# A change to a kernel

A Trainium2 kernel in Tile. Each change is traced through the code before it is run; then its result is given, and at the end why.

## The inputs

From the reference program:

~~~python
D_MODEL = 2048
BATCH = 1
SEQ = 512
DEPTH = 1
CTX_LEN = 256
GRID_W = 64
D_MIX = D_MODEL
D_FOURIER = D_MIX // 4
N_FGROUPS = 4
FG_DIM = D_FOURIER // N_FGROUPS
D_SSD = D_MIX - D_FOURIER
SSD_HEAD_DIM = 64
SSD_HEADS = D_SSD // SSD_HEAD_DIM
SSD_GROUPS = 4
HEADS_PER_GROUP = SSD_HEADS // SSD_GROUPS
D_STATE = 128
D_CONV = 5
CONV_DIM = D_SSD + 2 * SSD_GROUPS * D_STATE
CHUNK = 128
D_IN_PROJ = D_FOURIER + D_SSD + CONV_DIM + 2 * SSD_HEADS
D_FF = 4 * D_MODEL
EPS = 1e-6
kernel_name = 'hybrid_fnet_ssd_dit_trunk'
_drawn_inputs = setup_inputs
def setup_inputs(seed: int = 0) -> dict:
    key = jax.random.key(seed)
    ks = jax.random.split(key, 24)
    f32 = jnp.float32
    nrm = lambda k, shape, s: jax.random.normal(k, shape, f32) * s
    u_dt = jax.random.uniform(ks[12], (DEPTH, 2, SSD_HEADS), f32)
    dt0 = jnp.exp(u_dt * (np.log(0.1) - np.log(0.001)) + np.log(0.001)).astype(f32)
    dt_bias = dt0 + jnp.log(-jnp.expm1(-dt0))
    return {
        'x': nrm(ks[0], (BATCH, SEQ, D_MODEL), 1.0),
        'c': nrm(ks[1], (BATCH, D_MODEL), 1.0),
        'ctx': nrm(ks[2], (BATCH, CTX_LEN, D_MODEL), 1.0),
        'c_ctx': nrm(ks[3], (D_MODEL,), 1.0),
        'w_ada': nrm(ks[4], (DEPTH, D_MODEL, 6 * D_MODEL), 0.5 * D_MODEL ** -0.5),
        'b_ada': nrm(ks[5], (DEPTH, 6 * D_MODEL), 0.02),
        'g_mix': 1.0 + nrm(ks[6], (DEPTH, D_MODEL), 0.02),
        'w_in': nrm(ks[7], (DEPTH, D_MODEL, D_IN_PROJ), D_MODEL ** -0.5),
        'conv_w': nrm(ks[8], (DEPTH, D_CONV, CONV_DIM), D_CONV ** -0.5),
        'conv_b': nrm(ks[9], (DEPTH, CONV_DIM), 0.02),
        'dt_bias': dt_bias,
        'a_log': jnp.log(jax.random.uniform(ks[10], (DEPTH, 2, SSD_HEADS), f32, 1.0, 16.0)),
        'd_skip': 1.0 + nrm(ks[11], (DEPTH, SSD_HEADS), 0.1),
        'g_ssd_norm': 1.0 + nrm(ks[13], (DEPTH, D_SSD), 0.02),
        'w_fourier': nrm(ks[14], (DEPTH, N_FGROUPS, FG_DIM, FG_DIM), FG_DIM ** -0.5),
        'w_out': nrm(ks[15], (DEPTH, D_MIX, D_MODEL), D_MIX ** -0.5),
        'g_mlp': 1.0 + nrm(ks[16], (DEPTH, D_MODEL), 0.02),
        'w_mlp1': nrm(ks[17], (DEPTH, D_MODEL, D_FF), D_MODEL ** -0.5),
        'w_mlp2': nrm(ks[18], (DEPTH, D_FF, D_MODEL), D_FF ** -0.5),
        'g_final': 1.0 + nrm(ks[19], (D_MODEL,), 0.02),
    }
def setup_inputs(seed=0):
    import zlib
    import numpy as np
    out = dict(_drawn_inputs(seed))
    spreads = {}
    factors = {'ctx': 5.314,
     'c_ctx': 5.732,
     'g_mix': 7.429,
     'conv_b': 7.465,
     'd_skip': 35.752,
     'g_ssd_norm': 23.375,
     'g_mlp': 6.397,
     'g_final': 8.479}
    for name, (base, spread) in spreads.items():
        noise = np.random.default_rng([zlib.crc32(name.encode()), seed]).standard_normal(out[name].shape)
        drawn = base * np.exp(spread * noise) if base else spread * noise
        out[name] = __import__('jax').numpy.asarray(drawn.astype(out[name].dtype))
    for name, factor in factors.items():
        out[name] = (out[name] * factor).astype(out[name].dtype)
    return out
~~~

## The kernel

This version passes the check below.

~~~python
from contextlib import ExitStack
import concourse.bass as bass
import concourse.tile as tile
from concourse import mybir
from concourse._compat import with_exitstack
F32 = mybir.dt.float32
F32R = mybir.dt.float32r
AF = mybir.ActivationFunctionType
ALU = mybir.AluOpType
PSUM = bass.MemoryType.PSUM
DRAM = bass.MemoryType.DRAM
P = 128
D = 2048
KT = D // P
L = 512
LC = 256
NCH = L // P
NCC = LC // P
NG = 4
HG = 6
NH = NG * HG
FF = 8192
FC = 8
NFC = FF // P // FC
EPS = 1e-6
HALF = 1024
NL = L // 2 + 1
SLAB_IN = 944
NZ0 = 3
KNAT = 16
NSB = 15
BGS = 2
NBG = 4
NBZ = 8
SHARED = [(16 + k, 0) for k in range(2, 14)]
NZ1 = 9
N1S = 6
V_BADA = 0
V_GMIX = 96
V_GMLP = 112
V_GFIN = 128
V_GSSD = 144
V_DSK = 156
V_CW = 168
V_CB = 268
V_DTB = 288
V_N = 289
T_Z, T_X, T_B, T_C = 0, 12, 24, 28
@with_exitstack
def tile_hybrid_trunk(ctx, tc, xT, ctxT, cvec, ccol, vec, alog, w_ada, w_adr, w_ins, w_zs, w_in, w_dt, w_f, w_o, w_1s, w_1, w_2,
                      cst, sel_d, dft, cw_d, out):
    nc = tc.nc
    v = nc.vector
    s = nc.scalar
    te = nc.tensor
    const = ctx.enter_context(tc.tile_pool(name="const", bufs=1))
    big = ctx.enter_context(tc.tile_pool(name="big", bufs=16))
    dram = ctx.enter_context(tc.tile_pool(name="dram", bufs=1, space=DRAM))
    psa = ctx.enter_context(tc.tile_pool(name="psa", bufs=3, space=PSUM))
    psb = ctx.enter_context(tc.tile_pool(name="psb", bufs=5, space=PSUM))
    w_stack = ExitStack()
    pools = {}
    def open_weights(nraw, nsplit):
        pools["wp"] = w_stack.enter_context(tc.tile_pool(name="wp", bufs=nraw))
        pools["ws"] = w_stack.enter_context(tc.tile_pool(name="ws", bufs=nsplit))
    def acc(n=L):
        return psa.tile([P, L], F32, name="acc")[:, :n]
    def bank():
        return psb.tile([P, 512], F32, name="bank")
    def raw_tile():
        return pools["wp"].tile([P, HALF], F32, name="wraw")
    def load_split(src, n, b=None):
        with tc.high_priority():
            raw = raw_tile()[:, :n]
            hi = pools["ws"].tile([P, HALF], F32R, name="whi")[:, :n]
            lo = pools["ws"].tile([P, HALF], F32R, name="wlo")[:, :n]
            rv = raw if b is None else raw.rearrange("p (a b) -> p a b", b=b)
            nc.sync.dma_start(out=rv, in_=src)
            s.copy(hi, raw)
            v.tensor_sub(lo, raw, hi.bitcast(F32))
        if b is None:
            return hi, lo
        return hi.rearrange("p (a b) -> p a b", b=b), lo.rearrange("p (a b) -> p a b", b=b)
    def mm3(ps, a, b, first, last):
        te.matmul(ps, a[0], b[0], start=first, stop=False)
        te.matmul(ps, a[1], b[0], start=False, stop=False)
        te.matmul(ps, a[0], b[1], start=False, stop=last)
    def product(ps, src, x, cuts=(8, 16)):
        k0 = 0
        nk = len(x)
        for k1 in cuts:
            w = load_split(src[:, k0:k1], (k1 - k0) * src.shape[2], src.shape[2])
            for k in range(k0, k1):
                mm3(ps, (w[0][:, k - k0], w[1][:, k - k0]), x[k], k == 0, k == nk - 1)
            k0 = k1
    def big_pair():
        return big.tile([P, L], F32R, name="bh"), big.tile([P, L], F32R, name="bl")
    vt = const.tile([P, V_N], F32, name="vt")
    nc.sync.dma_start(out=vt, in_=vec)
    cstt = const.tile([P, 5, P], F32, name="cstt")
    ident, k_gt, k_lt, k_le, k_ge = (cstt[:, i] for i in range(5))
    ones = const.tile([P, P], F32, name="ones")
    v.memset(ones, 1.0)
    eps = const.tile([P, 1], F32, name="eps")
    v.memset(eps, EPS)
    mod = const.tile([P, 96], F32, name="mod")
    modc = const.tile([P, 32], F32, name="modc")
    part, partc = mod[:, 32:64], mod[:, 64:96]
    s1 = const.tile([P, KT], F32, name="s1")
    s1c = const.tile([P, KT], F32, name="s1c")
    s2 = const.tile([P, KT], F32, name="s2")
    cs = const.tile([P, KT], F32, name="cs")
    rstd_c = const.tile([P, LC], F32, name="rstd_c")
    def vcol(i):
        return vt[:, i:i + 1]
    def both_tables():
        return tc.keep_in_program_order(s.preload_act_table_set("natural_log_exp_and_others"))
    def issue_behind(ins, first):
        tc.add_manual_dep(ins.ins, first.ins.name,
                          mybir.DependencyInfo(mybir.DependencyClass.NoSync, mybir.DependencyReason.DATA),
                          reason="table set")
    def rstd_of(dst, ps, n, inv, pool, tags=("rs_m", "rs_t")):
        m = pool.tile([P, L], F32, name=tags[0])[:, :n]
        t = pool.tile([P, L], F32, name=tags[1])[:, :n]
        tables = both_tables()
        issue_behind(s.activation(t, ps, AF.Ln, bias=eps, scale=inv), tables)
        v.tensor_scalar(m, ps, inv, EPS, ALU.mult, ALU.add)
        s.activation(dst, t, AF.Exp, scale=-0.5)
        v.tensor_mul(t, dst, dst)
        v.scalar_tensor_tensor(t, m, -0.5, t, ALU.mult, ALU.mult)
        v.scalar_tensor_tensor(dst, t, 1.5, dst, ALU.add, ALU.mult)
    def modulate(hi, lo, src, rstd, scale, shift, tmp):
        v.scalar_tensor_tensor(tmp, src, scale, rstd, ALU.mult, ALU.mult)
        s.activation(hi, tmp, AF.Identity, bias=shift)
        v.scalar_tensor_tensor(lo, tmp, shift, hi.bitcast(F32), ALU.add, ALU.subtract)
    def ada_half(ch, hf, *sums):
        a = ara.tile([P, HALF], F32, name="araw")
        nc.sync.dma_start(out=a, in_=w_ada[ch, :, hf * HALF:(hf + 1) * HALF])
        for i, (dst, half, cond) in enumerate(sums):
            o = a if i == len(sums) - 1 else pools["ws"].tile([P, HALF], F32R, name="whi").bitcast(F32)
            first, last = vcol(V_BADA + ch), half[:, ch:ch + 1]
            v.tensor_tensor_reduce(o, a, cond[:, hf * HALF:(hf + 1) * HALF], 1.0, last if hf else first,
                                   ALU.mult, ALU.add, dst[:, ch:ch + 1] if hf else last)
    def spread(dst, i):
        for h in range(2):
            row = ara.tile([P, HALF], F32, name="araw")[:1]
            nc.sync.dma_start(out=row, in_=cvec[i:i + 1, h * HALF:(h + 1) * HALF])
            for j in range(2):
                ps = bank()
                te.matmul(ps, ones[:1], row[:, j * L:(j + 1) * L], start=True, stop=True)
                s.activation(dst[:, h * HALF + j * L:h * HALF + (j + 1) * L], ps, AF.Silu)
    def ada_rest(ci, pool, pool1):
        held = {}
        def step(k2):
            if k2 == 0:
                held["a"] = pool1.tile([P, 512], F32, name="adacc")
            a = held["a"]
            w = pool.tile([P, 2, 512], F32, name="araw")
            nc.sync.dma_start(out=w, in_=w_adr[ci - 8, k2])
            for j in range(2):
                k = 2 * k2 + j
                if k == 0:
                    v.tensor_scalar(a, w[:, j], cs[:, 0:1], None, ALU.mult)
                else:
                    v.scalar_tensor_tensor(a, w[:, j], cs[:, k:k + 1], a, ALU.mult, ALU.add)
            if k2 == 7:
                pt = bank()
                for j in range(4):
                    te.matmul(pt[:, 2 * j:2 * j + 2], a[:, j * P:(j + 1) * P], ones[:, 0:2], start=True, stop=True)
                sl = slice(ci * 4, ci * 4 + 4)
                v.tensor_add(mod[:, sl], pt[:, 0:8].rearrange("p (a b) -> p a b", b=2)[:, :, 0], vt[:, sl])
        return [lambda k2=k2: step(k2) for k2 in range(8)]
    smp_stack = ExitStack()
    smp = smp_stack.enter_context(tc.tile_pool(name="smp", bufs=1, side="right"))
    dt = smp.tile([P, 6, 2 * NH], F32, name="dt")
    dta = smp.tile([P, 6, 2 * NH], F32, name="dta")
    sdt = smp.tile([P, 6, 2 * NH], F32, name="sdt")
    dec = smp.tile([P, 6, 2 * NH], F32, name="dec")
    na = smp.tile([P, 2 * NH], F32, name="na")
    preh = smp.tile([56, L], F32R, name="preh")
    prel = smp.tile([56, L], F32R, name="prel")
    sel = smp.tile([56, 12, P], F32R, name="sel")
    open_weights(3, 2)
    ada_stack = ExitStack()
    ara1 = ada_stack.enter_context(tc.tile_pool(name="ara1", bufs=1))
    ara = ada_stack.enter_context(tc.tile_pool(name="ara", bufs=6))
    ccl = ara1.tile([P, 2 * HALF], F32, name="ccl")
    z_d = [dram.tile([P, L], F32, name=f"z{i}") for i in range(NZ1)]
    u_d = [dram.tile([P, L], F32, name=f"u{i}") for i in range(4)]
    y_d = [dram.tile([P, L], F32, name=f"y{i}") for i in range(13)]
    h_d = [[dram.tile([P, HG * 64], F32, name=f"h{d}{g}") for g in range(NG)] for d in range(2)]
    def dt_finish(ps, n, c0, pool, tags=("dtr", "dts")):
        r = pool.tile([48, L], F32, name=tags[0])[:, :n]
        s.activation(r, ps, AF.Identity, bias=vt[:48, V_DTB:V_DTB + 1])
        pt = bank()
        m = n // P
        w = m * 48
        for c in range(m):
            te.transpose(pt[:, c * 48:(c + 1) * 48], r[:, c * P:(c + 1) * P], ident[:48, :48])
        tmp = pool.tile([P, 4, NCH * 48], F32, name=tags[1])
        y, e, q, p = (tmp[:, i, :w] for i in range(4))
        v.tensor_copy(y, pt[:, :w])
        v.scalar_tensor_tensor(e, y, -1.0, y, ALU.mult, ALU.max)
        s.activation(e, e, AF.Exp, scale=-1.0)
        v.tensor_scalar(q, e, 2.0, None, ALU.add)
        v.reciprocal(q, q)
        v.tensor_mul(e, e, q)
        v.tensor_mul(q, e, e)
        v.tensor_scalar(p, q, 1.0 / 15, None, ALU.mult)
        for i in (13, 11, 9, 7, 5, 3):
            v.scalar_tensor_tensor(p, p, 1.0 / i, q, ALU.add, ALU.mult)
        v.scalar_tensor_tensor(p, p, 1.0, e, ALU.add, ALU.mult)
        v.tensor_scalar(y, y, 0.0, None, ALU.max)
        sl = slice(c0, c0 + m)
        def flat(t):
            return t[:, sl].rearrange("p a b -> p (a b)")
        v.scalar_tensor_tensor(flat(dt), p, 2.0, y, ALU.mult, ALU.add)
        v.tensor_mul(dta[:, sl], dt[:, sl], na.unsqueeze(1).broadcast_to([P, m, 48]))
        pd = bank()
        for c in range(m):
            te.matmul(pd[:, c * 48:c * 48 + 24], k_gt, dta[:, c0 + c, 0:24], start=True, stop=True)
            te.matmul(pd[:, c * 48 + 24:c * 48 + 48], k_lt, dta[:, c0 + c, 24:48], start=True, stop=True)
        s.activation(flat(sdt), pd[:, :w], AF.Exp)
        v.tensor_mul(sdt[:, sl], sdt[:, sl], dt[:, sl])
        pe = bank()
        te.matmul(pe[:, :w], ones, flat(dta), start=True, stop=True)
        s.activation(flat(dec), pe[:, :w], AF.Exp)
    todo = []
    def background(n):
        for _ in range(min(n, len(todo))):
            todo.pop(0)()
    def ctx_pair(i):
        def sums():
            ks = slice(2 * i, 2 * i + 2)
            v.scalar_tensor_tensor(s1c[:, ks], modc[:, 16 + 2 * i:18 + 2 * i], 1.0,
                                   vt[:, V_GMIX + 2 * i:V_GMIX + 2 * i + 2], ALU.add, ALU.mult)
        todo.extend([lambda ch=ch, hf=hf: ada_half(ch, hf, (modc, partc, ccl))
                     for ch in (16 + 2 * i, 17 + 2 * i, 2 * i, 2 * i + 1) for hf in range(2)
                     if (ch, hf) not in SHARED])
        todo.append(sums)
    for i in range(8):
        ctx_pair(i)
    xs_h = []
    with tc.tile_pool(name="st", bufs=1, side="right") as st, tc.tile_pool(name="st2", bufs=2, side="right") as st2, \
            tc.tile_pool(name="st4", bufs=3, side="right") as st4:
        cl = st.tile([P, 2 * HALF], F32, name="cl")
        xr = st.tile([P, KT, L], F32, name="xr")
        def ada_k(k):
            for ch in (16 + k, k):
                for hf in range(2):
                    if (ch, hf) in SHARED:
                        ada_half(ch, hf, (mod, part, cl), (modc, partc, ccl))
                    else:
                        ada_half(ch, hf, (mod, part, cl))
            v.scalar_tensor_tensor(s1[:, k:k + 1], mod[:, 16 + k:17 + k], 1.0, vcol(V_GMIX + k), ALU.add, ALU.mult)
        spread(cl, 0)
        nc.sync.dma_start(out=cs, in_=ccol)
        for h in range(8):
            sl = slice(h * 2, h * 2 + 2)
            nc.sync.dma_start(out=xr[:, sl], in_=xT[:, sl])
        s.activation(cs, cs, AF.Silu)
        qs = None
        for h in range(8):
            q = ara.tile([P, HALF], F32, name="araw")
            s.activation(q, xr[:, h * 2:h * 2 + 2].rearrange("p a b -> p (a b)"), AF.Square)
            if qs is not None:
                v.tensor_add(q, qs, q)
            qs = q
        ps = bank()
        for h in range(2):
            te.matmul(ps, ones, qs[:, h * L:(h + 1) * L], start=h == 0, stop=h == 1)
        rstd = st.tile([P, L], F32, name="rstd")
        rstd_of(rstd, ps, L, 1.0 / D, st2, ("sq", "sr"))
        spread(ccl, 1)
        ada_k(0)
        accs = [acc() for _ in range(3)] + [bank() for _ in range(5)]
        widths = [P, P, P, P, 48, P, P, P]
        for k in range(KT):
            if k < KNAT:
                w = raw_tile()[:, :SLAB_IN]
                nc.sync.dma_start(out=w, in_=w_ins[k])
            else:
                w = load_split(w_ins[k], SLAB_IN)
            if k == 1:
                nc.sync.dma_start(out=cstt, in_=cst)
                nc.sync.dma_start(out=na, in_=alog)
            hi, lo = big_pair()
            xs_h.append((hi, lo))
            tmp = st4.tile([P, L], F32, name="mtmp")
            v.tensor_mul(xr[:, k], xr[:, k], rstd)
            s.activation(tmp, xr[:, k], AF.Identity, bias=mod[:, k:k + 1], scale=s1[:, k:k + 1])
            s.copy(hi, tmp)
            o = 0
            for a, n in zip(accs, widths):
                if k < KNAT:
                    te.matmul(a[:n], w[:, o:o + n], tmp, start=k == 0, stop=k == KT - 1)
                else:
                    mm3(a[:n], (w[0][:, o:o + n], w[1][:, o:o + n]), (hi, lo), k == 0, k == KT - 1)
                o += n
            if k + 1 < KT:
                ada_k(k + 1)
            v.tensor_sub(lo, tmp, hi.bitcast(F32))
        xm = xs_h
        background(6)
        for i in range(4):
            u = st2.tile([P, L], F32, name="sr")
            v.tensor_copy(u, accs[i])
            nc.gpsimd.dma_start(out=u_d[i], in_=u)
        for i in range(NZ0):
            z = st2.tile([P, L], F32, name="sq")
            s.activation(z, accs[5 + i], AF.Silu)
            nc.gpsimd.dma_start(out=z_d[i], in_=z)
        s.activation(na, na, AF.Exp)
        v.tensor_scalar(na, na, -1.0, None, ALU.mult)
        dt_finish(accs[4][:48], L, 0, st)
        pp = bank()
        for c in range(NCH):
            te.matmul(pp[:24, c * P:(c + 1) * P], dta[:, c, 0:NH], k_le, start=True, stop=True)
            te.matmul(pp[32:56, c * P:(c + 1) * P], dta[:, c, NH:2 * NH], k_ge, start=True, stop=True)
        for b in (0, 32):
            s.copy(preh[b:b + 24], pp[b:b + 24, :])
            v.tensor_sub(prel[b:b + 24], pp[b:b + 24, :], preh[b:b + 24].bitcast(F32))
    gp_stack = ExitStack()
    gp1 = gp_stack.enter_context(tc.tile_pool(name="gp1", bufs=1, side="right"))
    gp2 = gp_stack.enter_context(tc.tile_pool(name="gp2", bufs=2, side="right"))
    zp_stack = ExitStack()
    zp = zp_stack.enter_context(tc.tile_pool(name="zp", bufs=2, side="right"))
    def ctx_stats():
        ps = bank()[:, :LC]
        for k4 in range(4):
            r = ara.tile([P, HALF], F32, name="araw").rearrange("p (a b) -> p a b", b=LC)
            nc.sync.dma_start(out=r, in_=ctxT[:, k4 * 4:k4 * 4 + 4])
            for j in range(4):
                k = k4 * 4 + j
                q = zp.tile([P, L], F32, name="zs")[:, :LC]
                s.activation(q, r[:, j], AF.Square)
                te.matmul(ps, ones, q, start=k == 0, stop=k == KT - 1)
        rstd_of(rstd_c, ps, LC, 1.0 / D, zp, ("zs", "zs"))
    def ctx_mod(i):
        r = ctp.tile([P, HALF], F32, name="cr").rearrange("p (a b) -> p a b", b=LC)
        nc.sync.dma_start(out=r, in_=ctxT[:, 4 * i:4 * i + 4])
        for j in range(4):
            k = 4 * i + j
            tmp = ctp.tile([P, LC], F32, name="ct")
            modulate(cmh[k], cml[k], r[:, j], rstd_c, s1c[:, k:k + 1], modc[:, k:k + 1], tmp)
    def z_tile(i, pool, name):
        ps = acc()
        product(ps, w_in[T_Z + i], xm)
        z = pool.tile([P, L], F32, name=name)
        s.activation(z, ps, AF.Silu)
        return z
    def z_spill(i):
        nc.gpsimd.dma_start(out=z_d[i], in_=z_tile(i, zp, "zs"))
    def fourier(g, fp, fp2, tb, cw, wf):
        u = fp2.tile([P, L], F32, name="fu")
        nc.gpsimd.dma_start(out=u, in_=u_d[g])
        pg = bank()
        for j in range(2):
            te.matmul(pg[:, j * P:(j + 1) * P], cw[:, j], wf[:, g], start=True, stop=True)
        gg = fp2.tile([P, 2 * P], F32, name="gg")
        s.copy(gg, pg[:, :2 * P])
        vv = fp2.tile([P, NCH, 2 * P], F32, name="vv")
        for c2 in range(2):
            pv = bank()
            for c in range(2):
                te.matmul(pv[:, c * 256:(c + 1) * 256], u[:, (c2 * 2 + c) * P:(c2 * 2 + c + 1) * P], gg,
                          start=True, stop=True)
            s.copy(vv[:, c2 * 2:c2 * 2 + 2], pv.rearrange("p (a b) -> p a b", b=256))
        pf = [bank()[:, :NL] for _ in range(2)]
        for j in range(2):
            for c in range(NCH):
                te.matmul(pf[j], vv[:, c, j * P:(j + 1) * P], tb[:, j * 4 + c], start=c == 0, stop=c == NCH - 1)
        a = fp2.tile([P, NL], F32, name="fa")
        s.copy(a, pf[0])
        f = fp2.tile([P, L], F32, name="ff")
        v.tensor_add(f[:, 0:NL], a, pf[1])
        v.tensor_sub(f[:, L - 1:NL - 1:-1], a[:, 1:L - NL + 1], pf[1][:, 1:L - NL + 1])
        nc.gpsimd.dma_start(out=y_d[g], in_=f)
    def conv(ps, t, row, o, raw):
        s.copy(raw, ps)
        ps = raw
        s.activation(o, ps, AF.Identity, bias=vcol(V_CB + t), scale=vcol(V_CW + t * 5 + 2))
        ar = o.rearrange("p (r c) -> p r c", c=row)
        pr = ps.rearrange("p (r c) -> p r c", c=row)
        for j in (0, 1, 3, 4):
            off = j - 2
            if off < 0:
                o_, i_ = ar[:, :, -off:], pr[:, :, :row + off]
            else:
                o_, i_ = ar[:, :, :row - off], pr[:, :, off:]
            v.scalar_tensor_tensor(o_, i_, vcol(V_CW + t * 5 + j), o_, ALU.mult, ALU.add)
        s.activation(o, o, AF.Silu)
    def to_tok(src, n, dst):
        pt = bank()
        for c in range(n // P):
            te.transpose(pt[:, c * P:(c + 1) * P], src[:, c * P:(c + 1) * P], ident)
        s.copy(dst, pt[:, :n].rearrange("p (c q) -> p c q", q=P))
    def lat_group(g, nbg, extra=None):
        def proj(t, o):
            ps = acc()
            product(ps, w_in[t], xm)
            conv(ps, t - T_X, 64, o, gp2.tile([P, L], F32, name="cvr"))
            background(nbg)
            return o
        bT = proj(T_B + g, gp1.tile([P, L], F32, name="bT"))
        b_tok = gp2.tile([P, NCH, P], F32, name="b_tok")
        to_tok(bT, L, b_tok)
        if extra:
            extra()
        x_tok = gp2.tile([P, NCH, HG * 64], F32, name="x_tok")
        xs_ = []
        for i in range(3):
            o = proj(T_X + g * 3 + i, gp2.tile([P, L], F32, name=f"xT{i}"))
            to_tok(o, L, x_tok[:, :, i * P:(i + 1) * P])
            xs_.append(o)
        cT = proj(T_C + g, gp2.tile([P, L], F32, name="cT"))
        return bT, b_tok, cT, xs_, x_tok
    with tc.tile_pool(name="fp", bufs=1, side="right") as fp, tc.tile_pool(name="fp2", bufs=1, side="right") as fp2:
        tb = fp.tile([P, 8, NL], F32, name="tb")
        cw = fp.tile([P, 2, P], F32, name="cw")
        wf = fp.tile([P, 4, P], F32, name="wf")
        nc.gpsimd.dma_start(out=cw, in_=cw_d)
        nc.gpsimd.dma_start(out=wf, in_=w_f)
        nc.gpsimd.dma_start(out=tb, in_=dft)
        nxt = lat_group(0, NBG, ctx_stats)
        for h in range(2):
            selr = raw_tile()[:56, :6 * P].rearrange("p (a b) -> p a b", b=P)
            nc.sync.dma_start(out=selr, in_=sel_d[:, h * 6:h * 6 + 6])
            s.copy(sel[:, h * 6:h * 6 + 6], selr)
        for g in range(4):
            fourier(g, fp, fp2, tb, cw, wf)
            z_spill(NZ0 + g)
            background(NBZ)
    background(len(todo))
    ada_stack.close()
    cm_stack = ExitStack()
    cmp_ = cm_stack.enter_context(tc.tile_pool(name="cmp", bufs=1))
    cmh = [cmp_.tile([P, LC], F32R, name=f"cmh{k}") for k in range(KT)]
    cml = [cmp_.tile([P, LC], F32R, name=f"cml{k}") for k in range(KT)]
    cm = list(zip(cmh, cml))
    ctp = zp_stack.enter_context(tc.tile_pool(name="ctp", bufs=3, side="right"))
    for i in range(4):
        if NZ0 + 4 + i < NZ1:
            z_spill(NZ0 + 4 + i)
        ctx_mod(i)
    zp_stack.close()
    cp_stack = ExitStack()
    cp = cp_stack.enter_context(tc.tile_pool(name="cp", bufs=1, side="right"))
    cp2 = cp_stack.enter_context(tc.tile_pool(name="cp2", bufs=2, side="right"))
    bgp = cp_stack.enter_context(tc.tile_pool(name="bgp", bufs=2, side="right"))
    bgp1 = cp_stack.enter_context(tc.tile_pool(name="bgp1", bufs=1, side="right"))
    for ci in range(8, 12):
        todo.extend(ada_rest(ci, bgp, bgp1))
    ps = acc(LC)[:48]
    product(ps, w_dt, cm)
    dt_finish(ps, LC, NCH, cp, ("cxs", "cx_tok"))
    for g in range(NG):
        b_tok = cp.tile([P, NCC, P], F32, name="cb_tok")
        x_tok = cp.tile([P, NCC, HG * 64], F32, name="cx_tok")
        for i in range(4):
            t = T_B + g if i == 0 else T_X + g * 3 + i - 1
            ps = acc(LC)
            product(ps, w_in[t], cm)
            o = cp2.tile([P, 2 * LC], F32, name="cva")
            conv(ps, t - T_X, LC, o[:, :LC], o[:, LC:])
            to_tok(o[:, :LC], LC, b_tok if i == 0 else x_tok[:, :, (i - 1) * P:i * P])
            background(2)
        for d in range(2):
            hsl = slice(d * NH + g * HG, d * NH + (g + 1) * HG)
            xs = cp.tile([P, NCC, HG, 64], F32, name="cxs")
            v.tensor_mul(xs, x_tok.rearrange("p c (h q) -> p c h q", q=64),
                         sdt[:, NCH:, hsl].unsqueeze(3).broadcast_to([P, NCC, HG, 64]))
            c0, c1 = (0, 1) if d == 0 else (1, 0)
            st_ps = [bank()[:, :HG * 64] for _ in range(2)]
            for c in (c0, c1):
                te.matmul(st_ps[c], b_tok[:, c], xs[:, c].rearrange("p h q -> p (h q)"), start=True, stop=True)
            h = cp.tile([P, HG, 64], F32, name="ch")
            v.tensor_mul(h, st_ps[c0].rearrange("p (h q) -> p h q", q=64),
                         dec[:, NCH + c1, hsl].unsqueeze(2).broadcast_to([P, HG, 64]))
            hf_ = h.rearrange("p h q -> p (h q)")
            v.tensor_add(hf_, hf_, st_ps[c1])
            nc.gpsimd.dma_start(out=h_d[d][g], in_=hf_)
    background(len(todo))
    cp_stack.close()
    cm_stack.close()
    sp_stack = ExitStack()
    sp = sp_stack.enter_context(tc.tile_pool(name="sp", bufs=1, side="right"))
    sp2 = sp_stack.enter_context(tc.tile_pool(name="sp2", bufs=2, side="right"))
    sbg = sp_stack.enter_context(tc.tile_pool(name="sbg", bufs=2, side="right"))
    sbg1 = sp_stack.enter_context(tc.tile_pool(name="sbg1", bufs=1, side="right"))
    for ci in range(12, NSB):
        todo.extend(ada_rest(ci, sbg, sbg1))
    def gate(i, u, z, qa):
        v.tensor_mul(u, u, z)
        if i == 0:
            s.activation(qa, u, AF.Square)
        else:
            q = sp2.tile([P, L], F32, name="ee")
            s.activation(q, u, AF.Square)
            v.tensor_add(qa, qa, q)
    def z_last():
        accs = [acc() for _ in range(3)]
        for k2 in range(8):
            w = load_split(w_zs[k2], 768, 384)
            for j in range(2):
                k = 2 * k2 + j
                for i in range(3):
                    sl = slice(i * P, (i + 1) * P)
                    mm3(accs[i], (w[0][:, j, sl], w[1][:, j, sl]), xm[k], k == 0, k == KT - 1)
        return accs
    def scan_group(g, bT, b_tok, cT, xT_, x_tok):
        pc = bank()
        for c in range(NCH):
            sl = slice(c * P, (c + 1) * P)
            te.matmul(pc[:, sl], bT[:, sl], cT[:, sl], start=True, stop=True)
        cbu = sp.tile([P, NCH, P], F32, name="cbu")
        cbl = sp.tile([P, NCH, P], F32, name="cbl")
        pcv = pc.rearrange("p (c q) -> p c q", q=P)
        v.tensor_mul(cbu, pcv, k_le.unsqueeze(1).broadcast_to([P, NCH, P]))
        v.tensor_mul(cbl, pcv, k_ge.unsqueeze(1).broadcast_to([P, NCH, P]))
        hg = sp.tile([P, 2, HG * 64], F32, name="hg")
        for d in range(2):
            nc.gpsimd.dma_start(out=hg[:, d], in_=h_d[d][g])
        qa = sp.tile([P, L], F32, name="qa")
        for i in range(3):
            h0 = g * HG + 2 * i
            hsl = [slice(d * NH + h0, d * NH + h0 + 2) for d in range(2)]
            xt = x_tok[:, :, i * P:(i + 1) * P].rearrange("p c (h q) -> p c h q", q=64)
            hs, xd = [], []
            for d in range(2):
                xs = sp.tile([P, NCH, 2, 64], F32, name="xs")
                v.tensor_mul(xs, xt, sdt[:, :NCH, hsl[d]].unsqueeze(3).broadcast_to([P, NCH, 2, 64]))
                pst = bank()
                order = list(range(NCH)) if d == 0 else list(range(NCH - 1, -1, -1))
                for c in order[:-1]:
                    te.matmul(pst[:, c * P:(c + 1) * P], b_tok[:, c], xs[:, c].rearrange("p h q -> p (h q)"),
                              start=True, stop=True)
                ht = sp.tile([P, NCH, P], F32, name=f"hs{d}")
                prev = hg[:, d, i * P:(i + 1) * P]
                lst = [None] * NCH
                lst[order[0]] = prev
                for c, cn in zip(order[:-1], order[1:]):
                    for hh in range(2):
                        q = slice(hh * 64, hh * 64 + 64)
                        v.scalar_tensor_tensor(ht[:, cn, q], prev[:, q], dec[:, c, hsl[d].start + hh:hsl[d].start + hh + 1],
                                               pst[:, c * P + hh * 64:c * P + hh * 64 + 64], ALU.mult, ALU.add)
                    prev = ht[:, cn]
                    lst[cn] = prev
                hs.append(lst)
                x_d = sp.tile([P, NCH, 2, 64], F32, name=f"xd{d}")
                v.tensor_mul(x_d, xt, dt[:, :NCH, hsl[d]].unsqueeze(3).broadcast_to([P, NCH, 2, 64]))
                xd.append(x_d)
            py = bank()
            for hf in range(2):
                cs = slice(2 * hf, 2 * hf + 2)
                rr = []
                for d in range(2):
                    if True:
                        r = sp2.tile([P, 2, 2, P], F32, name=f"r{d}")
                        v.tensor_mul(r, dta[:, cs, hsl[d]].unsqueeze(3).broadcast_to([P, 2, 2, P]),
                                     (k_le if d == 0 else k_ge).unsqueeze(1).unsqueeze(1).broadcast_to([P, 2, 2, P]))
                        rr.append(r.rearrange("p a b c -> p (a b c)"))
                sg = bank()
                for n in range(2):
                    te.matmul(sg, cstt[:, 1 + n], rr[n], start=n == 0, stop=n == 1)
                e = sp.tile([P, 2, 2, P], F32, name="e")
                s.activation(e.rearrange("p a b c -> p (a b c)"), sg, AF.Exp)
                ms = []
                for d in range(2):
                    m = sp.tile([P, 2, 2, P], F32, name=f"m{d}")
                    v.tensor_mul(m, e, (cbu if d == 0 else cbl)[:, cs].unsqueeze(2).broadcast_to([P, 2, 2, P]))
                    ms.append(m)
                for cc in range(2):
                    c = 2 * hf + cc
                    for hh in range(2):
                        for d in range(2):
                            te.matmul(py[hh * 64:hh * 64 + 64, c * P:(c + 1) * P], xd[d][:, c, hh], ms[d][:, cc, hh],
                                      start=c == 0 and d == 0, stop=c == NCH - 1 and d == 1)
            u = xT_[i]
            v.scalar_tensor_tensor(u, u, vcol(V_DSK + g * 3 + i), py, ALU.mult, ALU.add)
            for d in range(2):
                pb = bank()
                b = 32 * d
                te.matmul(pb, sel[b:b + 24, g * 3 + i], preh[b:b + 24], start=True, stop=False)
                te.matmul(pb, sel[b:b + 24, g * 3 + i], prel[b:b + 24], start=False, stop=True)
                ee = sp2.tile([P, L], F32, name="ee")
                s.activation(ee, pb, AF.Exp)
                po = bank()
                for c in range(NCH):
                    sl = slice(c * P, (c + 1) * P)
                    te.matmul(po[:, sl], hs[d][c], cT[:, sl], start=True, stop=True)
                v.tensor_mul(ee, po, ee)
                v.tensor_add(u, u, ee)
            if g < NG - 1:
                z = sp2.tile([P, L], F32, name="zt")
                nc.gpsimd.dma_start(out=z, in_=z_d[g * 3 + i])
                gate(i, u, z, qa)
            background(BGS)
        if g == NG - 1:
            background(len(todo))
            accs = z_last()
            between()
            for i in range(3):
                z = sp2.tile([P, L], F32, name="zt")
                s.activation(z, accs[i], AF.Silu)
                gate(i, xT_[i], z, qa)
        pn = bank()
        te.matmul(pn, ones, qa, start=True, stop=True)
        r = sp.tile([P, L], F32, name="xd0")
        rstd_of(r, pn, L, 1.0 / (HG * 64), sp2, ("ee", "zt"))
        for i in range(3):
            v.scalar_tensor_tensor(xT_[i], xT_[i], vcol(V_GSSD + g * 3 + i), r, ALU.mult, ALU.mult)
            if g < NG - 1:
                nc.gpsimd.dma_start(out=y_d[4 + g * 3 + i], in_=xT_[i])
        return xT_
    def cat_split(src):
        hi, lo = big_pair()
        s.copy(hi, src)
        v.tensor_sub(lo, src, hi.bitcast(F32))
        return hi, lo
    cat = []
    def between():
        for k in range(13):
            r = gp2.tile([P, L], F32, name="cvr")
            nc.gpsimd.dma_start(out=r, in_=y_d[k])
            cat.append(cat_split(r))
    for g in range(NG):
        cur = nxt
        ys = scan_group(g, *cur)
        if g + 1 < NG:
            nxt = lat_group(g + 1, 0)
    background(len(todo))
    for i in range(3):
        cat.append(cat_split(ys[i]))
    first = []
    for j in range(3):
        ps = acc()
        first.append(ps)
        k0 = 0
        for k1 in (8, 13):
            w = load_split(w_o[j][:, k0:k1], (k1 - k0) * P, P)
            for k in range(k0, k1):
                mm3(ps, (w[0][:, k - k0], w[1][:, k - k0]), cat[k], k == 0, False)
            k0 = k1
    sp_stack.close()
    gp_stack.close()
    smp_stack.close()
    xp = ctx.enter_context(tc.tile_pool(name="xp", bufs=1, side="right"))
    xp2 = ctx.enter_context(tc.tile_pool(name="xp2", bufs=2, side="right"))
    x2 = [xp.tile([P, L], F32, name=f"x2_{j}") for j in range(KT)]
    a1 = xp.tile([P, L], F32, name="nacc")
    g2_stack = ExitStack()
    g2p = g2_stack.enter_context(tc.tile_pool(name="g2", bufs=3, side="right"))
    for ci in range(NSB, 24):
        todo.extend(ada_rest(ci, g2p, g2p))
    def sumsq(accum, k):
        if k == 0:
            s.activation(accum, x2[k], AF.Square)
        else:
            q = xp2.tile([P, L], F32, name="nq")
            s.activation(q, x2[k], AF.Square)
            v.tensor_add(accum, accum, q)
    for j in range(KT):
        nc.sync.dma_start(out=x2[j], in_=xT[:, j])
        if j < 3:
            ps = first[j]
            w = load_split(w_o[j][:, 13:16], 3 * P, P)
            for k in range(13, KT):
                mm3(ps, (w[0][:, k - 13], w[1][:, k - 13]), cat[k], False, k == KT - 1)
        else:
            ps = acc()
            product(ps, w_o[j], cat)
        v.scalar_tensor_tensor(x2[j], ps, mod[:, 32 + j:33 + j], x2[j], ALU.mult, ALU.add)
        sumsq(a1, j)
        background((21 - NSB) // 2)
    v.scalar_tensor_tensor(s2, mod[:, 64:80], 1.0, vt[:, V_GMLP:V_GMLP + KT], ALU.add, ALU.mult)
    def norm(accum):
        ps = bank()
        te.matmul(ps, ones, accum, start=True, stop=True)
        r = xp.tile([P, L], F32, name="nr")
        rstd_of(r, ps, L, 1.0 / D, xp2, ("nq", "nt"))
        return r
    r = norm(a1)
    x3 = []
    accs = [acc() for _ in range(3)] + [bank() for _ in range(N1S - 3)]
    for k in range(KT):
        hi, lo = big_pair()
        x3.append((hi, lo))
        tmp = xp2.tile([P, L], F32, name="nq")
        modulate(hi, lo, x2[k], r, s2[:, k:k + 1], mod[:, 48 + k:49 + k], tmp)
        w = load_split(w_1s[k], N1S * P)
        for i in range(N1S):
            mm3(accs[i], (w[0][:, i * P:(i + 1) * P], w[1][:, i * P:(i + 1) * P]), (hi, lo), k == 0, k == KT - 1)
    hp_stack = ExitStack()
    hp = hp_stack.enter_context(tc.tile_pool(name="hp", bufs=10, side="right"))
    def hidden(ps):
        rl = xp2.tile([P, L], F32, name="rl")
        s.activation(rl, ps, AF.Relu)
        v.tensor_mul(rl, rl, rl)
        hi = hp.tile([P, L], F32R, name="hh")
        lo = hp.tile([P, L], F32R, name="hl")
        s.copy(hi, rl)
        v.tensor_sub(lo, rl, hi.bitcast(F32))
        return hi, lo
    a2 = a1
    for fc in range(NFC):
        hh = []
        for i in range(FC):
            t = fc * FC + i
            if t < N1S:
                ps = accs[t]
            else:
                ps = acc()
                product(ps, w_1[t - N1S], x3)
            hh.append(hidden(ps))
            background(4)
        for j in range(KT):
            ps = acc()
            w = load_split(w_2[fc, j], FC * P, P)
            for k in range(FC):
                mm3(ps, (w[0][:, k], w[1][:, k]), hh[k], k == 0, k == FC - 1)
            v.scalar_tensor_tensor(x2[j], ps, mod[:, 80 + j:81 + j], x2[j], ALU.mult, ALU.add)
            if fc == NFC - 1:
                sumsq(a2, j)
    r = norm(a2)
    for k in range(KT):
        v.scalar_tensor_tensor(x2[k], x2[k], vcol(V_GFIN + k), r, ALU.mult, ALU.mult)
        (nc.sync if k % 2 else nc.scalar).dma_start(out=out[k * P:(k + 1) * P], in_=x2[k])
    hp_stack.close()
    g2_stack.close()
    w_stack.close()
def _loaded(nc, dst, src):
    nc.sync.dma_start(out=dst, in_=src)
    return dst
def kernel(**inputs):
    import numpy as np
    import concourse.bacc as _bacc
    from concourse.bass_utils import run_bass_kernel_spmd as _run
    g = {k: np.asarray(a) for k, a in inputs.items()}
    f = np.float32
    def cols(a):
        return np.ascontiguousarray(a.reshape(-1, P).T)
    def ptile(a, n):
        k = a.shape[0] // P
        return np.ascontiguousarray(a.reshape(k, P, a.shape[1] // n, n).transpose(2, 1, 0, 3))
    xT = np.ascontiguousarray(g['x'][0].T.reshape(KT, P, L).transpose(1, 0, 2))
    ctxT = np.ascontiguousarray(g['ctx'][0].T.reshape(KT, P, LC).transpose(1, 0, 2))
    cvec = np.stack([g['c'][0], g['c_ctx']])
    cw = np.ascontiguousarray(g['conv_w'][0].T.reshape(20, P, 5).transpose(1, 0, 2).reshape(P, 100))
    dtb = np.zeros((P, 1), f)
    dtb[:48, 0] = g['dt_bias'][0].reshape(48)
    vec = np.concatenate([cols(g['b_ada'][0]), cols(g['g_mix'][0]), cols(g['g_mlp'][0]), cols(g['g_final']),
                          cols(g['g_ssd_norm'][0]), cols(np.repeat(g['d_skip'][0], 64)), cw, cols(g['conv_b'][0]),
                          dtb], 1)
    alog = np.ascontiguousarray(np.broadcast_to(g['a_log'][0].reshape(1, 48), (P, 48)))
    ccol = np.ascontiguousarray(g['c'][0].reshape(KT, P).T)
    w_ada = np.ascontiguousarray(g['w_ada'][0][:, :2 * D].T).reshape(32, P, D)
    w_adr = np.ascontiguousarray(g['w_ada'][0][:, 2 * D:].reshape(8, 2, P, 16, 512).transpose(3, 0, 2, 1, 4))
    wi = g['w_in'][0]
    w_ins = np.ascontiguousarray(np.concatenate([wi[:, 0:512], wi[:, 4608:4656], wi[:, 512:512 + NZ0 * P]], 1)).reshape(
        KT, P, SLAB_IN)
    w_zs = np.ascontiguousarray(wi[:, 512 + NZ1 * P:512 + 12 * P].reshape(8, 2, P, 384).transpose(0, 2, 1, 3))
    w_in = ptile(wi[:, 512:4608], P)
    w_dt = ptile(wi[:, 4608:], 48)[0]
    w_f = np.ascontiguousarray(g['w_fourier'][0].transpose(1, 0, 2))
    w_o = ptile(g['w_out'][0], P)
    w_1s = np.ascontiguousarray(g['w_mlp1'][0][:, :N1S * P]).reshape(KT, P, N1S * P)
    w_1 = ptile(g['w_mlp1'][0][:, N1S * P:], P)
    w_2 = np.ascontiguousarray(g['w_mlp2'][0].reshape(NFC, FC, P, KT, P).transpose(0, 3, 2, 1, 4))
    i = np.arange(P)
    k_, s_ = i[:, None], i[None, :]
    cst = np.ascontiguousarray(np.stack([k_ == s_, k_ > s_, k_ < s_, k_ <= s_, k_ >= s_], 1).astype(f))
    sel_d = np.zeros((56, 12, P), f)
    for j in range(12):
        for q in range(P):
            sel_d[j * 2 + q // 64, j, q] = 1.0
            sel_d[32 + j * 2 + q // 64, j, q] = 1.0
    t = np.arange(L)
    ang = 2 * np.pi * ((t[:, None] * t[None, :NL]) % L) / L
    dft = np.concatenate([np.cos(ang).reshape(4, P, NL), np.sin(ang).reshape(4, P, NL)]).transpose(1, 0, 2)
    dft = np.ascontiguousarray(dft.astype(f))
    ang = 2 * np.pi * ((k_ * s_) % P) / P
    cw_d = np.ascontiguousarray(np.stack([np.cos(ang) / 256.0, -np.sin(ang) / 256.0], 1).astype(f))
    loc = locals()
    names = ["xT", "ctxT", "cvec", "ccol", "vec", "alog", "w_ada", "w_adr", "w_ins", "w_zs", "w_in", "w_dt", "w_f", "w_o", "w_1s", "w_1", "w_2",
             "cst", "sel_d", "dft", "cw_d"]
    nc = _bacc.Bacc("TRN2", target_bir_lowering=False, num_devices=1)
    arrays, args = {}, []
    for n in names:
        a = loc[n]
        arrays[f"in_{n}_dram"] = a
        args.append(nc.dram_tensor(f"in_{n}_dram", a.shape, mybir.dt.from_np(a.dtype), kind="ExternalInput").ap())
    args.append(nc.dram_tensor("out_0_dram", (D, L), F32, kind="ExternalOutput").ap())
    with tile.TileContext(nc) as tc:
        tile_hybrid_trunk(tc, *args)
    r = _run(nc, [arrays], core_ids=[0])
    o = r.results[0]["out_0_dram"]
    return np.ascontiguousarray(o.T).reshape(1, L, D)
~~~

## The check

Each version is built for the chip and then run in the instruction-level simulator with its race detector on. The run must end, and the outputs must be finite and agree with the reference within bounds. A version can fail by a data race, a semaphore race, a deadlock, NaN or inf, wrong values, a read of memory that it has not written, or a refusal by the build. The simulator fills memory that was never written with NaN and refuses most reads of bytes that still belong to an earlier tile. Tile gives a tile its slot at its first write; tiles of one tag take their slots in the order in which the code first writes them, while other ready work may be reordered; a deadlock over slots is found when the kernel is built. The race detector takes semaphore waits and drains, with what follows from them, as order. Queue order serves between TensorE's matmuls and transposes, except in the row-tile case below; on another engine it does not order a compute instruction's write after an earlier compute instruction's read, whatever the distance. It also counts as data races, when nothing orders them, two engines on one PSUM bank and 32-partition quadrant, reads included; two matmuls from different row tiles of one tiling mode into one bank and quadrant; and two Pool instructions in which different Q7 cores both read or both write the same 16 partitions, the cores being counted from each operand's start partition. A wait on an engine's compute instruction covers its earlier compute instructions. Most reads of SBUF or PSUM bytes last written under another tensor's name are refused, padding included.

## Change 1, to the kernel above

~~~diff
--- before.py
+++ after.py
@@ -107,8 +107,8 @@
     modc = const.tile([P, 32], F32, name="modc")
     part, partc = mod[:, 32:64], mod[:, 64:96]
     s1 = const.tile([P, KT], F32, name="s1")
-    s1c = const.tile([P, KT], F32, name="s1c")
-    s2 = const.tile([P, KT], F32, name="s2")
+    s1c = s1
+    s2 = s1
     cs = const.tile([P, KT], F32, name="cs")
     rstd_c = const.tile([P, LC], F32, name="rstd_c")
     def vcol(i):
@@ -177,9 +177,10 @@
     sdt = smp.tile([P, 6, 2 * NH], F32, name="sdt")
     dec = smp.tile([P, 6, 2 * NH], F32, name="dec")
     na = smp.tile([P, 2 * NH], F32, name="na")
-    preh = smp.tile([56, L], F32R, name="preh")
-    prel = smp.tile([56, L], F32R, name="prel")
-    sel = smp.tile([56, 12, P], F32R, name="sel")
+    pre = smp.tile([56, 2, L], F32R, name="pre")
+    pch = smp.tile([112, 2, 2, P], F32R, name="pch")
+    sel = smp.tile([112, 72], F32R, name="sel")
+    selp = smp.tile([56, 12, P], F32R, name="selp")
     open_weights(3, 2)
     ada_stack = ExitStack()
     ara1 = ada_stack.enter_context(tc.tile_pool(name="ara1", bufs=1))
@@ -313,13 +314,34 @@
         s.activation(na, na, AF.Exp)
         v.tensor_scalar(na, na, -1.0, None, ALU.mult)
         dt_finish(accs[4][:48], L, 0, st)
-        pp = bank()
-        for c in range(NCH):
-            te.matmul(pp[:24, c * P:(c + 1) * P], dta[:, c, 0:NH], k_le, start=True, stop=True)
-            te.matmul(pp[32:56, c * P:(c + 1) * P], dta[:, c, NH:2 * NH], k_ge, start=True, stop=True)
-        for b in (0, 32):
-            s.copy(preh[b:b + 24], pp[b:b + 24, :])
-            v.tensor_sub(prel[b:b + 24], pp[b:b + 24, :], preh[b:b + 24].bitcast(F32))
+        scr = ara.tile([P, HALF], F32, name="araw")
+        v.memset(scr[:, :896], 0.0)
+        hs_ = ara.tile([P, HALF], F32, name="araw").bitcast(F32R)
+        lp = scr[:, 0:448].rearrange("p (d c h) -> p d c h", d=2, c=NCH)
+        lc = scr[:, 448:896].rearrange("p (d f h) -> p d f h", d=2, f=2)
+        for d in range(2):
+            mask = k_le if d == 0 else k_ge
+            for o in (0, 32):
+                v.tensor_copy(lp[:, d, :, o:o + NH], dta[:, :NCH, d * NH:(d + 1) * NH])
+            for f in range(2):
+                for o in (0, 64):
+                    v.tensor_copy(lc[:, d, f, o:o + 48].rearrange("p (c h) -> p c h", c=NCH),
+                                  dta[:, :NCH, d * NH + f * 12:d * NH + f * 12 + 12])
+            pp = bank()
+            for c in range(NCH):
+                te.matmul(pp[:56, c * P:(c + 1) * P], lp[:, d, c], mask, start=True, stop=True)
+            hi = hs_[:, d * L:(d + 1) * L]
+            s.copy(pre[0:32, d], pp[0:32, :])
+            s.copy(hi[32:56], pp[32:56, :])
+            v.tensor_sub(pre[32:56, d], pp[32:56, :], hi[32:56].bitcast(F32))
+            pg = bank()[:, :2 * P]
+            for f in range(2):
+                te.matmul(pg[:112, f * P:(f + 1) * P], lc[:, d, f], mask, start=True, stop=True)
+            hi = hs_[:, d * L:d * L + 2 * P]
+            po = pch[:, d].rearrange("p f s -> p (f s)")
+            s.copy(po[0:64], pg[0:64])
+            s.copy(hi[64:112], pg[64:112])
+            v.tensor_sub(po[64:112], pg[64:112], hi[64:112].bitcast(F32))
     gp_stack = ExitStack()
     gp1 = gp_stack.enter_context(tc.tile_pool(name="gp1", bufs=1, side="right"))
     gp2 = gp_stack.enter_context(tc.tile_pool(name="gp2", bufs=2, side="right"))
@@ -372,7 +394,7 @@
                 te.matmul(pf[j], vv[:, c, j * P:(j + 1) * P], tb[:, j * 4 + c], start=c == 0, stop=c == NCH - 1)
         a = fp2.tile([P, NL], F32, name="fa")
         s.copy(a, pf[0])
-        f = fp2.tile([P, L], F32, name="ff")
+        f = gp2.tile([P, L], F32, name="cvr")
         v.tensor_add(f[:, 0:NL], a, pf[1])
         v.tensor_sub(f[:, L - 1:NL - 1:-1], a[:, 1:L - NL + 1], pf[1][:, 1:L - NL + 1])
         nc.gpsimd.dma_start(out=y_d[g], in_=f)
@@ -423,10 +445,10 @@
         nc.gpsimd.dma_start(out=wf, in_=w_f)
         nc.gpsimd.dma_start(out=tb, in_=dft)
         nxt = lat_group(0, NBG, ctx_stats)
-        for h in range(2):
-            selr = raw_tile()[:56, :6 * P].rearrange("p (a b) -> p a b", b=P)
-            nc.sync.dma_start(out=selr, in_=sel_d[:, h * 6:h * 6 + 6])
-            s.copy(sel[:, h * 6:h * 6 + 6], selr)
+        selr = raw_tile()[:112, :72]
+        nc.sync.dma_start(out=selr, in_=sel_d)
+        s.copy(sel, selr)
+        s.copy(selp.rearrange("p j (h q) -> p (j h) q", q=64), selr[:56, :NH].unsqueeze(2).broadcast_to([56, NH, 64]))
         for g in range(4):
             fourier(g, fp, fp2, tb, cw, wf)
             z_spill(NZ0 + g)
@@ -551,38 +573,29 @@
                 v.tensor_mul(x_d, xt, dt[:, :NCH, hsl[d]].unsqueeze(3).broadcast_to([P, NCH, 2, 64]))
                 xd.append(x_d)
             py = bank()
-            for hf in range(2):
-                cs = slice(2 * hf, 2 * hf + 2)
-                rr = []
-                for d in range(2):
-                    if True:
-                        r = sp2.tile([P, 2, 2, P], F32, name=f"r{d}")
-                        v.tensor_mul(r, dta[:, cs, hsl[d]].unsqueeze(3).broadcast_to([P, 2, 2, P]),
-                                     (k_le if d == 0 else k_ge).unsqueeze(1).unsqueeze(1).broadcast_to([P, 2, 2, P]))
-                        rr.append(r.rearrange("p a b c -> p (a b c)"))
-                sg = bank()
-                for n in range(2):
-                    te.matmul(sg, cstt[:, 1 + n], rr[n], start=n == 0, stop=n == 1)
-                e = sp.tile([P, 2, 2, P], F32, name="e")
-                s.activation(e.rearrange("p a b c -> p (a b c)"), sg, AF.Exp)
+            for hh in range(2):
+                h = h0 + hh
                 ms = []
                 for d in range(2):
-                    m = sp.tile([P, 2, 2, P], F32, name=f"m{d}")
-                    v.tensor_mul(m, e, (cbu if d == 0 else cbl)[:, cs].unsqueeze(2).broadcast_to([P, 2, 2, P]))
+                    sg = bank()
+                    te.matmul(sg, sel[:56, h:h + 1].broadcast_to([56, P]), pre[:, d], start=True, stop=False)
+                    j = 24 + (h % 12) * NCH
+                    te.matmul(sg, pch[:, d, h // 12], sel[:, j:j + NCH].unsqueeze(2).broadcast_to([112, NCH, P]),
+                              start=False, stop=True)
+                    e = sp.tile([P, NCH, P], F32, name=f"e{d}")
+                    s.activation(e.rearrange("p a b -> p (a b)"), sg, AF.Exp)
+                    m = sp.tile([P, NCH, P], F32, name=f"m{d}")
+                    v.scalar_tensor_tensor(m, e, 1.0, cbu if d == 0 else cbl, ALU.min, ALU.mult)
                     ms.append(m)
-                for cc in range(2):
-                    c = 2 * hf + cc
-                    for hh in range(2):
-                        for d in range(2):
-                            te.matmul(py[hh * 64:hh * 64 + 64, c * P:(c + 1) * P], xd[d][:, c, hh], ms[d][:, cc, hh],
-                                      start=c == 0 and d == 0, stop=c == NCH - 1 and d == 1)
+                for c in range(NCH):
+                    for d in range(2):
+                        te.matmul(py[hh * 64:hh * 64 + 64, c * P:(c + 1) * P], xd[d][:, c, hh], ms[d][:, c],
+                                  start=c == 0 and d == 0, stop=c == NCH - 1 and d == 1)
             u = xT_[i]
             v.scalar_tensor_tensor(u, u, vcol(V_DSK + g * 3 + i), py, ALU.mult, ALU.add)
             for d in range(2):
                 pb = bank()
-                b = 32 * d
-                te.matmul(pb, sel[b:b + 24, g * 3 + i], preh[b:b + 24], start=True, stop=False)
-                te.matmul(pb, sel[b:b + 24, g * 3 + i], prel[b:b + 24], start=False, stop=True)
+                te.matmul(pb, selp[:, g * 3 + i], pre[:, d], start=True, stop=True)
                 ee = sp2.tile([P, L], F32, name="ee")
                 s.activation(ee, pb, AF.Exp)
                 po = bank()
@@ -770,11 +783,12 @@
     i = np.arange(P)
     k_, s_ = i[:, None], i[None, :]
     cst = np.ascontiguousarray(np.stack([k_ == s_, k_ > s_, k_ < s_, k_ <= s_, k_ >= s_], 1).astype(f))
-    sel_d = np.zeros((56, 12, P), f)
-    for j in range(12):
-        for q in range(P):
-            sel_d[j * 2 + q // 64, j, q] = 1.0
-            sel_d[32 + j * 2 + q // 64, j, q] = 1.0
+    sel_d = np.zeros((112, 72), f)
+    for h in range(NH):
+        sel_d[[h, 32 + h], h] = 1.0
+    for h in range(12):
+        for c in range(NCH):
+            sel_d[[c * 12 + h, 64 + c * 12 + h], 24 + h * NCH + c] = -1.0
     t = np.arange(L)
     ang = 2 * np.pi * ((t[:, None] * t[None, :NL]) % L) / L
     dft = np.concatenate([np.cos(ang).reshape(4, P, NL), np.sin(ang).reshape(4, P, NL)]).transpose(1, 0, 2)
~~~

### Trace

1. Hunks in order.
- H1: `s1c` and `s2` become the tile `s1` ([128,16] fp32, const).
- H2: `preh`, `prel`, old `sel` give way to `pre` [56,2,512], `pch` [112,2,2,128], `sel` [112,72], `selp` [56,12,128], all F32R in `smp`.
- H3: prefix sums rebuilt through two "araw" tiles (`scr`, `hs_`), banks `pp` and `pg` per direction.
- H4: Fourier `f` moves to tag "cvr" of `gp2` (2 slots).
- H5: one load of `sel_d`, copies into `sel` and a broadcast copy into `selp`.
- H6: the decay matrix comes from two F32R matmuls per (hh, d) into `sg`, Exp, then min and mult; the `py` loop goes hh outermost; `pb` is one matmul.
- H7: host `sel_d` becomes [112,72].

2. H1, lifetimes. `s1[:, k]` is written in `ada_k(k)` and read as `scale=s1[:, k:k + 1]` in trip k of the k-loop. Does a `sums` write `s1c` before those reads? `todo` first drains at `background(6)`, after the loop ends at k=15, so all reads of `s1` precede it in program order and Tile orders the writes behind them. The eight `sums` write columns 0..15 by `background(len(todo))`, before `ctx_mod` reads `s1c`. `s2` is written after the `w_o` loop, long after `ctx_mod(3)`. The three lifetimes are disjoint.

3. H2, space. Before, per partition: 2048+2048+6144 = 10240 B. After: `pre` 4096, `pch` 2048, `sel` 288, `selp` 6144 = 12576 B, a growth of 2336 B plus padding. H1 frees 128 B, H4 frees 2 KiB in the Fourier phase. In the scan phase tags r0, r1 of `sp2` (2 tags × 2 slots × 2 KiB = 8 KiB) go and one 2 KiB tag comes. The other phases that hold `smp` grow by about 2.2 KiB; the padded peak is not formed here.

4. H3, layout. `lp` = 448 = 2·4·56 columns, `lc` = 448 = 2·2·112. `memset(scr[:, :896])` covers both. `lp[:, d, c]` holds 24 heads at columns 0..23 and 32..55, zeros at 24..31. `lc[:, d, f]` holds (c,h) at c·12+h and 64+c·12+h, zeros at 48..63. So `pp[:56]` and `pg[:112]` are written on every partition: four matmuls fill columns 0..511 of `pp`, two fill 0..255 of `pg`. Each is `start=True, stop=True` with no accumulation. `pre[0:32]` takes the rounded high part, `pre[32:56]` the remainder; `po[0:64]` and `po[64:112]` likewise. All rows later read have a writer. Start partitions are 0, 32 and 64, and each `tensor_sub` has one PSUM and one SBUF input on the same partitions. `hi[64:112]` and `hi[32:56]` are disjoint partitions of `hs_`. Two "araw" tiles of six slots are live and both release inside this block; bank use is two new ones per direction after `accs` are evacuated.

5. H3, the view. `hs_` is an F32 tile viewed as F32R, written by ScalarE and read back by VectorE as F32. No matmul reads it. The name is unchanged, so the read belongs to the writing tile. If the write did not round, the low part would be computed against an unrounded value and come out zero, costing precision only; the Trainium skill does not say how rounding to float32r is done.

6. H3, PSUM sharing. `s.copy(pre[0:32], pp[0:32])` is quadrant 0; `s.copy(hi[32:56])` then `tensor_sub` share quadrant 1, ordered by the dependency on `hi`. For `pg`, VectorE reads 64..111 after `hi[64:112]` is written, and a wait on that ScalarE instruction covers the earlier copy. No unordered pair remains.

7. H4. "cvr" slots: `lat_group(0)` releases its raw tiles after each conv; `f` for g=0..3 alternates over two slots, each released by its DMA to `y_d[g]`. Columns 0..256 and 511 down to 257 are all written. No cycle forms.

8. H5 and H7. `selr[:56, :24]` has ones at (h,h) and (32+h,h). `selp[p, j, hh·64+q] = selr[p, 2j+hh]`, matching the old selection on both the high and low rows. The source has step 0 on its last dim, dim 0 intact. Column 24+h·4+c runs to 24+44+3 = 71, inside 72.

9. H6, arithmetic. First matmul: `sg[m, (c,s)]` = high+low of cum_d[h, c, s] for every m. Second: contraction over 112 rows of `pch[p, m]` × sel[p, j+c], giving −cum_d[head, c, m], head = (h//12)·12 + h%12 = h. Check h=0: f=0, j=24; h=13: f=1, j=28; h=23: f=1, j=68..71. Forward, cum[s]−cum[m] sums t in (m, s], which the old `k_gt`·`k_le` product gave. Backward with `k_ge`, the sum covers [s, m), as `k_lt` gave. Signs agree.

10. H6, overflow. In the masked-out triangle the exponent is positive. Can it pass 88.7? `na` reaches −16 and dt is around 0.1 and more for some heads, so 127 steps can sum past 200, and fp32 Exp overflows to +inf in `e`. `min(e, 1.0)` gives 1 before the multiply with the zero mask, so `m` is finite and no NaN arises. The check asks for finite outputs; the inf lives only in `e`. Whether the simulator refuses an intermediate inf is not stated in the printed lines; this is the open risk.

11. H6, precision. Cumulative sums of a few hundred in fp32 carry errors near 1e-4 at worst after the high/low split; the diagonal is clamped at 1. That is small relative error in the decay.

12. H6, `py` flags. hh=0 writes quadrants 0–1: c=0,d=0 starts and clears that bank's bits for those quadrants; c=1..3,d=0 find clear bits and overwrite; d=1 adds. hh=1 starts on quadrants 2–3 only, which the Trainium skill ("PSUM — Partial Sum Buffer") states are independent. `sg` is one full-bank group of two.

13. H6, operands. Contractions are 56 and 112 rows, both starting at partition 0, so both sit at row position 0; queue order covers them. The old `pb` matmuls at row 32 vanish, removing a row-tile concern. The stationary operand `sel[:56, h:h+1].broadcast_to([56, P])` and the moving operand have step 0 in a free dim; the Trainium skill limits partitions to dim 0 and that holds here. Builder acceptance of step 0 for F32R is not printed. Moving size 4·128 = 512 fits one bank. Banks live: `py` plus `sg`, under five. Tags m0, m1 (one slot each) release after hh=0's matmuls, and e0, e1 after the `v.scalar_tensor_tensor` that reads them, before hh=1 writes.

14. Weighing. No fault is certain from the printed lines. Possible ones, in order met: a build refusal over step-0 F32R operands or the 2.2 KiB growth, then a refusal of the inf in `e`. The riskiest access is the overflowing Exp, closed for the outputs by `v.scalar_tensor_tensor(m, e, 1.0, ..., ALU.min, ALU.mult)`. The forecast is a narrow pass.

Verdict before the run: it passes the check (chance of passing: 50 in 100).

### Result

The version produced NaN or inf.

~~~text
NonfiniteError: dt.float32@bank_3691_set:[[512, 128], [1, 512]]_acted has 26888 nonfinite elements, 41.02783203125%
~~~

## Trying a fix

Step 10 found this fault and left it open. The message's [512, 128], [1, 512] pattern fits `sg`, and its `_acted` result fits the Exp into `e`; 26888 overflowed values fit within the 32512 masked-out triangle elements. `ALU.min` runs only after that Exp.

~~~diff
--- before.py
+++ after.py
@@ -584,5 +584,7 @@
                               start=False, stop=True)
                     e = sp.tile([P, NCH, P], F32, name=f"e{d}")
-                    s.activation(e.rearrange("p a b -> p (a b)"), sg, AF.Exp)
+                    ef = e.rearrange("p a b -> p (a b)")
+                    v.tensor_scalar(ef, sg, 0.0, None, ALU.min)
+                    s.activation(ef, ef, AF.Exp)
                     m = sp.tile([P, NCH, P], F32, name=f"m{d}")
                     v.scalar_tensor_tensor(m, e, 1.0, cbu if d == 0 else cbl, ALU.min, ALU.mult)
~~~

The kept triangle has exponents at or below zero up to rounding, so clamping there changes nothing that counts, and Exp now stays near 1 or below. `e` is reused in place, so no space or bank is added. Other Exp inputs from `pre` are non-positive prefix sums. What remains is precision: differences of prefix sums in the thousands may carry errors near 1e-3, and the nonfinite stop could have hidden a wrong value. Chance of passing: 80 in 100.

The patched version passed the check.

The pass confirms that clamping `sg` at 0 before the Exp removes the overflow and that the values still agree within the bounds; the patched version was not run on a chip. It cures the fault by forming no inf at all. It adds one VectorE instruction per `sg` and gives up no part of the change. The remaining `ALU.min` has almost nothing left to cut.

## Why change 1 failed

The deciding rule comes from the check, which lists NaN or inf as a failure, and from the message: the simulator stops at an activation's nonfinite result, whether or not later lines would mask it. Before the change, `k_gt` and `k_lt` against the masked `dta` summed only non-positive terms, so Exp could not overflow in either triangle.

On a chip, likely only the checker objects (not run): by the code, min(+inf or a huge value, 1.0) is 1, and the zero mask then gives 0. The Trainium skill ("ScalarE: Activation LUTs") gives +Inf for an infinite input to exp and mentions clamping of out-of-range inputs.

The trace in hindsight. Step 10 found the overflow and the right line, then discounted it: "The check asks for finite outputs; the inf lives only in `e`." The check does ask for finite outputs, but it also lists "NaN or inf" as a failure without that limit. The step's own arithmetic (127 steps summing past 200, limit 88.7) made an inf in `e` near certain for some head, on any schedule.

Step 14 then ranked it as merely possible and called it "closed for the outputs" by the `ALU.min` line, which runs after Exp and cannot undo an inf already written. Step 9 checked signs inside the kept triangle and did not note that the old masked product bounded the exponent at 0 everywhere.

Step 11 took the cumulative sums to be "a few hundred". The message points higher: 26888 of 32512 elements past 88.7 means, if the terms are about even, an overflow from about 13 steps apart, so near 7 per step and near 900 over a chunk. Its error estimate was therefore too low, though the values still passed the bounds.

The other suspicions of step 14, step-0 F32R operands and space, were unfounded: the patched version keeps both and passes.

To carry over. When a masked sum feeding Exp is replaced by a difference of prefix sums, check the exponent's sign and size in the masked-out triangle. A clamp placed after Exp leaves an inf on the way, which this check counts as a failure.
